# A change to a kernel

A Trainium2 kernel in Tile for eight cores. Each change is traced through the code before it is run; then its result is given, and at the end why.

## The inputs

From the reference program:

~~~python
D_MODEL = 2048
BATCH = 1
SEQ = 512
DEPTH = 1
HEAD_DIM = 64
N_HEADS_A = 16
N_HEADS_B = 16
N_KV_B = 2
REP_B = N_HEADS_B // N_KV_B
D_A = N_HEADS_A * HEAD_DIM
D_B = N_HEADS_B * HEAD_DIM
D_KV_B = N_KV_B * HEAD_DIM
D_MIX = D_A + D_B
IN_COLS = 3 * D_A + D_B + 2 * D_KV_B
N_ALIBI = N_HEADS_A + N_HEADS_B
DILATED_CFG = ((128, 1), (512, 4), (2048, 16))
SWA_WINDOW = 128
BLK = 128
D_FF = -(-(8 * D_MODEL) // (3 * 256)) * 256
EPS = 1e-6
kernel_name = "hybrid_dilated_swa_sink_alibi"
_drawn_inputs = setup_float32
def setup_float32(seed: int = 0) -> dict:
    key = jax.random.key(0)
    ks = jax.random.split(key, 12)
    f32 = jnp.float32
    x = jax.random.normal(ks[0], (BATCH, SEQ, D_MODEL), f32)
    attn_norm = 1.0 + 0.05 * jax.random.normal(ks[1], (DEPTH, D_MODEL), f32)
    w_in = jax.random.normal(ks[2], (DEPTH, D_MODEL, IN_COLS), f32) * D_MODEL ** -0.5
    sinks = 0.5 * jax.random.normal(ks[3], (DEPTH, N_HEADS_B), f32)
    out_norm_a = 1.0 + 0.05 * jax.random.normal(ks[4], (DEPTH, D_A), f32)
    out_norm_b = 1.0 + 0.05 * jax.random.normal(ks[5], (DEPTH, D_B), f32)
    w_out = jax.random.normal(ks[6], (DEPTH, D_MIX, D_MODEL), f32) * D_MIX ** -0.5
    ffn_norm = 1.0 + 0.05 * jax.random.normal(ks[7], (DEPTH, D_MODEL), f32)
    w_gate = jax.random.normal(ks[8], (DEPTH, D_MODEL, D_FF), f32) * D_MODEL ** -0.5
    w_up = jax.random.normal(ks[9], (DEPTH, D_MODEL, D_FF), f32) * D_MODEL ** -0.5
    w_down = jax.random.normal(ks[10], (DEPTH, D_FF, D_MODEL), f32) * D_FF ** -0.5
    final_norm = 1.0 + 0.05 * jax.random.normal(ks[11], (D_MODEL,), f32)
    return {"x": x, "attn_norm": attn_norm, "w_in": w_in, "sinks": sinks,
            "out_norm_a": out_norm_a, "out_norm_b": out_norm_b, "w_out": w_out,
            "ffn_norm": ffn_norm, "w_gate": w_gate, "w_up": w_up, "w_down": w_down,
            "final_norm": final_norm}
def setup_float32(seed=0):
    import zlib
    import numpy as np
    out = dict(_drawn_inputs(seed))
    spreads = {}
    factors = {}
    for name, (base, spread) in spreads.items():
        noise = np.random.default_rng([zlib.crc32(name.encode()), seed]).standard_normal(out[name].shape)
        drawn = base * np.exp(spread * noise) if base else spread * noise
        out[name] = __import__('jax').numpy.asarray(drawn.astype(out[name].dtype))
    for name, factor in factors.items():
        out[name] = (out[name] * factor).astype(out[name].dtype)
    return out
def setup_inputs():
    return {k: jnp.asarray(v).astype(jnp.bfloat16) for k, v in setup_float32(0).items()}
~~~

## The kernel

This version passes the check below.

~~~python
import contextlib
import numpy as np
from concourse import mybir
import concourse.bass as bass
from concourse.masks import make_identity
ALL = ("core_a", "core_b", "hbm")
BF = mybir.dt.bfloat16
F32 = mybir.dt.float32
F32R = mybir.dt.float32r
ACT = mybir.ActivationFunctionType
ALU = mybir.AluOpType
AX = mybir.AxisListType
ET = mybir.EngineType
EPS = 1e-6
NEG = -1e30
D = 2048
def input_shard_spec():
    return {
        "sinks": (None, ALL),
        "out_norm_a": (None, ALL),
        "out_norm_b": (None, ALL),
        "w_out": (None, None, ALL),
        "ffn_norm": (None, ALL),
        "w_gate": (None, None, ALL),
        "w_up": (None, None, ALL),
        "w_down": (None, None, ALL),
        "final_norm": (ALL,),
    }
def tables():
    p = np.arange(128)[:, None]
    j = np.arange(512)[None, :]
    dist = 384 + p - j
    mult = ((dist <= 128).astype(np.float64) + (dist % 4 == 0) + (dist % 16 == 0)) * (dist >= 0)
    lnm = np.where(mult > 0, np.log(np.maximum(mult, 1e-9)), NEG).astype(np.float32)
    idx = np.arange(32, dtype=np.float64)
    s = np.exp2(-8.0 * (idx + 1.0) / 32)
    sa, sb = s[0::2], s[1::2]
    sl = np.stack([[-sa[2 * c], -sa[2 * c + 1], -sb[2 * c], -sb[2 * c + 1]] for c in range(8)])
    return lnm, np.broadcast_to(sl[:, None, :], (8, 128, 4)).astype(np.float32).copy()
def weave(dense, light):
    n, m = len(dense), len(light)
    i = 0
    for j, f in enumerate(light):
        f()
        upto = (j + 1) * n // m
        while i < upto:
            dense[i]()
            i += 1
    while i < n:
        dense[i]()
        i += 1
def kernel(tc, ins, outs):
    nc = tc.nc
    G = [list(range(8))]
    x = ins["x"][0]
    w_in = ins["w_in"][0]
    out = outs[0][0]
    lnm_np, sl_np = tables()
    lnm_d = nc.inline_tensor(lnm_np, name="lnm")
    sl_d = nc.inline_tensor(sl_np, name="slopes")
    def after(later, earlier):
        tc.add_manual_dep(later.ins, earlier.ins.name,
                          mybir.DependencyInfo(mybir.DependencyClass.Sync, mybir.DependencyReason.DATA), reason="order")
    with contextlib.ExitStack() as st:
        st.enter_context(tc.manual_schedule(engines={ET.PE, ET.DVE, ET.Activation, ET.Pool, ET.SP}))
        pool = st.enter_context(tc.sbuf_pool(name="sb", bufs=1))
        rot = st.enter_context(tc.sbuf_pool(name="rot", bufs=3))
        attn_cm = tc.sbuf_pool(name="attn", bufs=1, side="right")
        attn = attn_cm.__enter__()
        psum = st.enter_context(tc.psum_pool(name="ps", bufs=1))
        upl = st.enter_context(tc.sbuf_pool(name="upl", bufs=2))
        early_cm = tc.sbuf_pool(name="early", bufs=1)
        early = early_cm.__enter__()
        nbufs = {"mm": 3, "S": 2, "PT": 2, "po": 1}
        def bank(tag, shape, dt=F32):
            return psum.tile(shape, dt, tag=tag, name=tag, bufs=nbufs[tag])
        GX = pool.tile([128, 4, 8, 260], BF, name="GX")
        G2 = pool.tile([128, 4, 8, 258], BF, name="G2")
        AC = pool.tile([128, 2, 5, 8, 256], BF, name="AC")
        AR = pool.tile([128, 2, 4, 256], BF, name="AR")
        wd = pool.tile([128, 6, 8, 256], BF, name="wd")
        wdf = wd[:].rearrange("p j r f -> p (j r f)")
        acf = AC[:].rearrange("p h j r f -> p (h j r f)")
        xT = wdf[:, 0:8192].rearrange("p (k s) -> p k s", k=16)
        xs = [wdf[:, 8192:10240], wdf[:, 10240:12288], acf[:, 0:2048], acf[:, 2048:4096]]
        wkv = acf[:, 4096:8192].rearrange("p (k c) -> p k c", k=16)
        g2f = G2[:].rearrange("p t r f -> p (t r f)")
        gxf = GX[:].rearrange("p i r f -> p (i r f)")
        cc = st.enter_context(
            tc.collective(replica_groups=G, shared_outs=[t[:] for t in (GX, G2, AC, AR)], sems=26)
        )
        sems = list(cc.sems)
        def bcast(dst, src, pattern, sizes=None):
            sem = sems.pop(0)
            inc = cc.remote_dma_broadcast_einops(dst.bitcast(F32), src.bitcast(F32), remote_sem=sem, repeat=pattern,
                                                 sizes=sizes)
            trig = cc.last_trigger
            cc.wait_inc(sem, inc, acquire=[dst])
            return trig
        xv = x.rearrange("(t p) d -> p t d", p=128)
        wA = [g2f[:, 4128 + 2048 * i:4128 + 2048 * i + 2048].rearrange("p (k c) -> p k c", k=16) for i in range(2)]
        wA.append(acf[:, 16896:18944].rearrange("p (k c) -> p k c", k=16))
        wA.append(acf[:, 10240:12288].rearrange("p (k c) -> p k c", k=16))
        wv = w_in.rearrange("(k p) c -> p k c", p=128)
        gains = early.tile([16, 128], BF, name="gains")
        gain2 = early.tile([4, 128], BF, name="gain2")
        aux = AR[:].rearrange("p h b f -> p (h b f)").bitcast(F32)
        lnm, dist = aux[:, 0:512], aux[:, 512:1024]
        slc = pool.tile([128, 4], F32, name="slc")
        snk = pool.tile([128, 2], BF, name="snk")
        def ld_x(t):
            nc.sync.dma_start(out=xs[t], in_=xv[:, t, :])
        def ld_wa(kc):
            for i in range(3):
                nc.sync.dma_start(out=wA[i][:, 4 * kc:4 * kc + 4, :],
                                  in_=wv[:, 4 * kc:4 * kc + 4, bass.ds(pid * 128 + 1024 * i, 128)])
        nc.scalar.dma_start(out=gains[0:16, :], in_=ins["attn_norm"][0].rearrange("(k p) -> k p", p=128))
        nc.scalar.dma_start(out=gain2[0:1, :], in_=ins["out_norm_a"][:, :])
        nc.scalar.dma_start(out=gain2[1:2, :], in_=ins["out_norm_b"][:, :])
        nc.scalar.dma_start(out=gain2[2:4, :], in_=ins["ffn_norm"][0].rearrange("(k p) -> k p", p=128))
        ld_x(0)
        ld_x(1)
        pid = nc.sync.partition_id()
        ld_wa(0)
        ld_x(2)
        ld_x(3)
        ld_wa(1)
        nc.sync.dma_start(out=slc[:], in_=sl_d[bass.ds(pid, 1), :, :].rearrange("o p f -> (o p) f"))
        nc.sync.dma_start(out=snk[:], in_=ins["sinks"][:, :].to_broadcast([128, 2]))
        ld_wa(2)
        ld_wa(3)
        nc.sync.dma_start(out=lnm[:, 256:512], in_=lnm_d[:, 256:512])
        for kc in range(2):
            nc.sync.dma_start(out=wkv[:, 8 * kc:8 * kc + 8, :], in_=wv[:, 8 * kc:8 * kc + 8, 4096:4352])
        for kc in range(2):
            nc.sync.dma_start(out=wA[3][:, 8 * kc:8 * kc + 8, :],
                              in_=wv[:, 8 * kc:8 * kc + 8, bass.ds(pid * 128 + 3072, 128)])
        nc.sync.dma_start(out=lnm[:, 0:256], in_=lnm_d[:, 0:256])
        wo = pool.tile([128, 16, 256], BF, name="wo")
        xo = pool.tile([128, 4, 256], BF, name="xo")
        gf = pool.tile([128, 256], BF, name="gf")
        def ld_wo(q, gate=None):
            d = nc.sync.dma_start(out=wo[:, 8 * q:8 * q + 8, :],
                                  in_=ins["w_out"][0].rearrange("(k p) c -> p k c", p=128)[:, 8 * q:8 * q + 8, :])
            if gate is not None:
                after(d, gate)
        ld_wo(0)
        wgu = {}
        def ld_up(n, b, gate, p=pool, qs=(0, 1)):
            lo = min(256 * b, 448)
            if (n, b) not in wgu:
                wgu[n, b] = p.tile([128, 16, 256], BF, name=f"{n}{b}", bufs=1)
            for q in qs:
                d = nc.sync.dma_start(out=wgu[n, b][:, 8 * q:8 * q + 8, :],
                                      in_=ins[n][0].rearrange("(k p) c -> p k c", p=128)[:, 8 * q:8 * q + 8, lo:lo + 256])
                after(d, gate)
        warm = pool.tile([128, 512], BF, name="warm")
        nc.vector.memset(warm[:], 0.5)
        idb = pool.tile([128, 128], BF, name="idb")
        make_identity(nc, idb[:])
        idf = pool.tile([128, 128], F32, name="idf")
        make_identity(nc, idf[:])
        onf = pool.tile([128, 128], F32, name="onf")
        nc.vector.memset(onf[:], 1.0)
        onr = pool.tile([128, 128], F32R, name="onr")
        nc.vector.tensor_copy(out=onr[:], in_=onf[:])
        onb = pool.tile([128, 1], BF, name="onb")
        nc.vector.memset(onb[:], 1.0)
        mhalf = pool.tile([128, 4], F32, name="mhalf")
        nc.vector.memset(mhalf[:], -0.5)
        gc = pool.tile([128, 4], F32, name="gc")
        gcb = pool.tile([128, 16], BF, name="gcb")
        gcf = pool.tile([128, 16], F32, name="gcf")
        mhs = pool.tile([128, 1], F32, name="mhs")
        epst = pool.tile([128, 1], F32, name="epst")
        nc.vector.memset(epst[:], EPS)
        def rstd_from(dst, src, n):
            w = int(np.prod(dst.shape[1:]))
            nc.gpsimd.tensor_scalar(out=dst, in0=src, scalar1=1.0 / n, scalar2=EPS, op0=ALU.mult, op1=ALU.add)
            nc.gpsimd.tensor_tensor(out=dst, in0=dst, in1=mhalf[:, 0:w], op=ALU.pow)
        def diag(rstd, n):
            dg = rot.tile([128, n, 128], F32R, name="dg", bufs=2)
            for t in range(n):
                nc.vector.tensor_scalar(out=dg[:, t, :], in0=idf[:], scalar1=rstd[:, t:t + 1], scalar2=None,
                                        op0=ALU.mult)
            return dg
        def bc_diag(dst, dg, n):
            ps = bank("S", [128, 128 * n])
            for t in range(n):
                nc.tensor.matmul(ps[:, t * 128:(t + 1) * 128], onr[:], dg[:, t, :], start=True, stop=True)
            nc.scalar.copy(out=dst, in_=ps[:])
        def bc_rows(dst, rstd, n):
            bc_diag(dst, diag(rstd, n), n)
        nc.gpsimd.iota(dist, pattern=[[-1, 512]], base=384, channel_multiplier=1,
                       allow_small_or_imprecise_dtypes=True)
        mA = [attn.tile([128, 512], F32, name=f"mA{h}") for h in range(2)]
        mB = [attn.tile([128, 256], F32, name=f"mB{h}") for h in range(2)]
        nsk = pool.tile([128, 2], F32, name="nsk")
        LB0 = [attn.tile([128, 129], F32, name=f"LBz{h}") for h in range(2)]
        LB = [[attn.tile([128, 257], F32, name=f"LB{h}{i}") for i in range(2)] for h in range(2)]
        def biases():
            nc.vector.tensor_scalar(out=nsk[:], in0=snk[:], scalar1=-1.0, scalar2=None, op0=ALU.mult)
            for h in range(2):
                nc.vector.tensor_copy(out=LB0[h][:, 128:129], in_=nsk[:, h:h + 1])
                for i in range(2):
                    nc.vector.tensor_copy(out=LB[h][i][:, 256:257], in_=nsk[:, h:h + 1])
                nc.vector.tensor_scalar(out=mB[h][:], in0=dist[:, 256:512], scalar1=slc[:, 2 + h:3 + h], scalar2=None,
                                        op0=ALU.mult)
                nc.gpsimd.affine_select(out=mB[h][:], in_=mB[h][:], compare_op=ALU.is_ge, fill=NEG, base=128,
                                        pattern=[[-1, 256]], channel_multiplier=1)
                nc.gpsimd.affine_select(out=mB[h][:], in_=mB[h][:], compare_op=ALU.is_ge, fill=NEG, base=-1,
                                        pattern=[[1, 256]], channel_multiplier=-1)
        def bias_a(c):
            cs = slice(256 * c, 256 * c + 256)
            for h in range(2):
                nc.vector.scalar_tensor_tensor(out=mA[h][:, cs], in0=dist[:, cs], scalar=slc[:, h:h + 1],
                                               in1=lnm[:, cs], op0=ALU.mult, op1=ALU.add)
        ssq = pool.tile([128, 4, 4], F32, name="ssq")
        rstd1 = pool.tile([128, 4], F32, name="rstd1")
        r1bc = attn.tile([128, 512], F32, name="r1bc")
        qT, kT, vA = [attn.tile([128, 512], BF, name=n) for n in ("qTa", "kTa", "vA")]
        qTb, kTb = [attn.tile([128, 512], BF, name=n) for n in ("qTb", "kTb")]
        vB = attn.tile([128, 256], BF, name="vB")
        acc = {}
        def x_tr(t, kh, act=False, tag="PT"):
            def f():
                tp = bank(tag, [128, 8, 128], BF)
                for k in range(8):
                    nc.tensor.transpose(tp[:, k, :], xs[t][:, (8 * kh + k) * 128:(8 * kh + k + 1) * 128], idb[:])
                if act:
                    for k in range(8):
                        nc.scalar.mul(xT[:, 8 * kh + k, t * 128:(t + 1) * 128], tp[:, k, :],
                                      gcf[:, 8 * kh + k:8 * kh + k + 1])
                    return
                nc.vector.tensor_tensor(out=xT[:, 8 * kh:8 * kh + 8, t * 128:(t + 1) * 128], in0=tp[:],
                                        in1=gcb[:, 8 * kh:8 * kh + 8].unsqueeze(2).to_broadcast([128, 8, 128]),
                                        op=ALU.mult)
            return f
        def x_sq(t, q, n):
            w = D // n
            junk = acf[:, 14848:16896]
            nc.scalar.activation(out=junk[:, 0:w], in_=xs[t][:, q * w:(q + 1) * w], func=ACT.Square,
                                 accum_out=ssq[:, t, q:q + 1])
        def x_rstd(hf, n):
            ts = slice(2 * hf, 2 * hf + 2)
            if n == 1:
                rstd_from(rstd1[:, ts], ssq[:, ts, 0], D)
            else:
                nc.vector.reduce_sum(out=rstd1[:, ts], in_=ssq[:, ts, 0:n], axis=AX.X)
                rstd_from(rstd1[:, ts], rstd1[:, ts], D)
        def qk_a(kc, hf, part=None):
            k0, k1 = {None: (0, 4), 0: (0, 2), 1: (2, 4)}[part]
            def f():
                if kc == 0 and k0 == 0:
                    acc["qk", hf] = bank("mm", [128, 2, 256])
                qk = acc["qk", hf]
                for k in range(4 * kc + k0, 4 * kc + k1):
                    r = xT[:, k, 256 * hf:256 * hf + 256]
                    nc.tensor.matmul(qk[:, 0, :], wA[0][:, k, :], r, start=k == 0, stop=k == 15, skip_group_check=True)
                    nc.tensor.matmul(qk[:, 1, :], wA[1][:, k, :], r, start=False, stop=k == 15, skip_group_check=True)
            return f
        def ev_qk(hf):
            qk = acc["qk", hf]
            hs = slice(256 * hf, 256 * hf + 256)
            nc.vector.scalar_tensor_tensor(out=qT[:, hs], in0=qk[:, 0, :], scalar=0.125, in1=r1bc[:, hs],
                                           op0=ALU.mult, op1=ALU.mult)
            nc.vector.tensor_tensor(out=kT[:, hs], in0=qk[:, 1, :], in1=r1bc[:, hs], op=ALU.mult)
        def v_a(kc, hf, part=None):
            k0, k1 = {None: (0, 4), 0: (0, 2), 1: (2, 4)}[part]
            def f():
                if kc == 0 and k0 == 0:
                    acc["v", hf] = bank("mm", [128, 2, 128])
                v = acc["v", hf]
                for k in range(4 * kc + k0, 4 * kc + k1):
                    for t in range(2):
                        nc.tensor.matmul(v[:, t, :], xT[:, k, 256 * hf + t * 128:256 * hf + (t + 1) * 128],
                                         wA[2][:, k, :], start=(k == 0 and t == 0), stop=k == 15,
                                         skip_group_check=True)
            return f
        def ev_v(hf):
            for t in range(2):
                nc.scalar.mul(vA[:, 256 * hf + t * 128:256 * hf + (t + 1) * 128], acc["v", hf][:, t, :],
                              rstd1[:, 2 * hf + t:2 * hf + t + 1])
        wg = acf[:, 12288:14336].rearrange("p (k i c) -> p k i c", k=16, i=2)
        xg = acf[:, 8192:10240].rearrange("p (k c) -> p k c", k=16)
        KVR = acf[:, 18944:20480].rearrange("p (r f) -> p r f", r=8)
        rg = pool.tile([128, 1], F32, name="rg")
        kk = early.tile([128, 2, 64], BF, name="kk")
        kvs = early.tile([128, 192], BF, name="kvs")
        def kv_prep(kc):
            ks = slice(8 * kc, 8 * kc + 8)
            for i in range(2):
                nc.gpsimd.tensor_copy(out=wg[:, ks, i, :], in_=wkv[:, ks, bass.ds(grp * 64 + 128 * i, 64)])
        def kv_x():
            nc.gpsimd.tensor_copy(out=xg, in_=xT[:, :, bass.ds(tok * 128, 128)])
        def kv_mm(k0):
            def f():
                if k0 == 0:
                    acc["kv"] = bank("mm", [128, 128])
                for k in range(k0, k0 + 8):
                    nc.tensor.matmul(acc["kv"][:], xg[:, k, :], wg[:, k, :, :].rearrange("p a b -> p (a b)"),
                                     start=k == 0, stop=k == 15)
            return f
        def kv_ev():
            p = acc["kv"]
            nc.vector.tensor_scalar(out=kk[:], in0=p[:, 0:64].unsqueeze(1).to_broadcast([128, 2, 64]),
                                    scalar1=rg[:], scalar2=None, op0=ALU.mult)
            nc.scalar.mul(kvs[:, 128:192], p[:, 64:128], rg[:])
        def kv_send():
            tp = bank("PT", [128, 128], BF)
            nc.tensor.transpose(tp[:], kk[:].rearrange("p a b -> p (a b)"), idb[:])
            nc.vector.tensor_copy(out=kvs[:, 0:128], in_=tp[:])
            bcast(KVR, kvs[:], "R p f -> S p R f")
        def kv_recv():
            nc.gpsimd.tensor_copy(out=kTb[:].rearrange("p (t f) -> p t f", t=4), in_=KVR[:, bass.ds(grp * 4, 4), 0:128])
            nc.gpsimd.tensor_copy(out=vB[:].rearrange("p (t f) -> p t f", t=4), in_=KVR[:, bass.ds(grp * 4, 4), 128:192])
        def q_b(c, hf):
            def f():
                hs = slice(256 * hf, 256 * hf + 256)
                if c == 0:
                    acc["qb"] = bank("mm", [128, 256])
                for k in range(4 * c, 4 * c + 4):
                    nc.tensor.matmul(acc["qb"][:], wA[3][:, k, :], xT[:, k, hs], start=k == 0, stop=k == 15)
                if c == 3:
                    nc.vector.scalar_tensor_tensor(out=qTb[:, hs], in0=acc["qb"][:], scalar=0.125, in1=r1bc[:, hs],
                                                   op0=ALU.mult, op1=ALU.mult)
            return f
        trig = {}
        def attention(is_a, hf):
            q, k, v = (qT, kT, vA) if is_a else (qTb, kTb, vB)
            go, gcol = (0, 0) if is_a else (2, 1)
            st8 = {}
            def s1(t):
                def f():
                    k0 = 0 if is_a else max(0, t - 1)
                    nb = t + 1 - k0
                    nk = nb * 128
                    nm = rot.tile([128, 2], F32, name="nm", bufs=4)
                    ss = rot.tile([128, 2], F32, name="ss", bufs=4)
                    sps, Ls, Ps = [], [], []
                    for h in range(2):
                        hp = slice(64 * h, 64 * h + 64)
                        sp = bank("S", [128, 512])
                        nc.tensor.matmul(sp[:, 0:nk], q[hp, t * 128:(t + 1) * 128], k[hp, k0 * 128:k0 * 128 + nk],
                                         start=True, stop=True)
                        sps.append(sp)
                    for h in range(2):
                        if is_a:
                            L = attn.tile([128, 512], F32, name="L", bufs=3)
                            bias, init, ne = mA[h][:, 512 - nk:512], 3e38, nk
                        else:
                            L = LB0[h] if t == 0 else LB[h][t % 2]
                            bias, init, ne = mB[h][:, 256 - nk:256], nsk[:, h:h + 1], nk + 1
                        nc.vector.tensor_tensor_reduce(out=L[:, 0:nk], in0=sps[h][:, 0:nk], in1=bias, scale=-1.0,
                                                       scalar=init, op0=ALU.add, op1=ALU.min,
                                                       accum_out=nm[:, h:h + 1])
                        P = attn.tile([128, 513], BF, name="P", bufs=4)
                        nc.scalar.activation(out=P[:, 0:ne], in_=L[:, 0:ne], func=ACT.Exp, bias=nm[:, h:h + 1],
                                             scale=-1.0, accum_out=ss[:, h:h + 1])
                        Ps.append(P)
                    st8[t] = (k0, nb, nk, Ps, ss)
                return f
            def s1b(t):
                def f():
                    k0, nb, nk, Ps, ss = st8[t]
                    nc.vector.reciprocal(out=ss[:], in_=ss[:])
                    Pns = []
                    for h in range(2):
                        Pn = attn.tile([128, 512], BF, name="Pn", bufs=4)
                        nc.vector.tensor_scalar(out=Pn[:, 0:nk], in0=Ps[h][:, 0:nk], scalar1=ss[:, h:h + 1],
                                                scalar2=None, op0=ALU.mult)
                        Pns.append(Pn)
                    st8[t] = (k0, nb, nk, Pns)
                return f
            def s2(t):
                def f():
                    k0, nb, nk, Ps = st8[t]
                    pt = bank("PT", [128, 2, nk], BF)
                    for h in range(2):
                        for b in range(nb):
                            nc.tensor.transpose(pt[:, h, b * 128:(b + 1) * 128], Ps[h][:, b * 128:(b + 1) * 128], idb[:])
                    pts = attn.tile([128, 2, 512], BF, name="pts", bufs=2)
                    (nc.scalar.copy if t == 3 and is_a else nc.vector.tensor_copy)(out=pts[:, :, 0:nk], in_=pt[:])
                    st8[t] = (k0, nb, pts)
                return f
            def s3(t):
                def f():
                    k0, nb, pts = st8[t]
                    if t % 2 == 0:
                        st8["sq"] = attn.tile([128, 256], BF, name="sq", bufs=2)
                        st8["sd"] = attn.tile([128, 2, 130], BF, name="sd", bufs=4)
                    sq, sd = st8["sq"], st8["sd"]
                    po = bank("po", [128, 128])
                    for h in range(2):
                        hp = slice(64 * h, 64 * h + 64)
                        for b in range(nb):
                            kb = k0 + b
                            vv = (v[:, kb * 128 + 64 * h:kb * 128 + 64 * h + 64] if is_a
                                  else v[:, kb * 64:kb * 64 + 64])
                            nc.tensor.matmul(po[hp, :], vv, pts[:, h, b * 128:(b + 1) * 128], start=b == 0,
                                             stop=b == nb - 1)
                    i = t % 2
                    nc.scalar.activation(out=sq[:, 128 * i:128 * i + 128], in_=po[:], func=ACT.Square)
                    nc.scalar.mul(sd[:, i, 0:128], po[:], gc[:, gcol:gcol + 1])
                return f
            def s4():
                sq, sd = st8["sq"], st8["sd"]
                pq = bank("po", [128, 2])
                for i in range(2):
                    nc.tensor.matmul(pq[:, i:i + 1], sq[:, 128 * i:128 * i + 128], onb[:], start=True, stop=True)
                trig[is_a, hf] = nc.scalar.copy(out=sd[:, :, 128:130].bitcast(F32).rearrange("p t o -> p (t o)"),
                                                in_=pq[:])
                gw = GX[:, go + hf, :, :]
                bcast(gw, sd[:].rearrange("p t f -> p (t f)"), "R p f -> S p R f")
            return {"s1": s1, "s1b": s1b, "s2": s2, "s3": s3, "s4": s4}
        x1 = pool.tile([128, 4, 256], F32, name="x1")
        rab = pool.tile([128, 2, 4], F32, name="rab")
        def w_out(hf):
            st8 = {}
            def part(t, i):
                def f():
                    if i == 1:
                        st8[1, t] = bank("mm", [128, 256])
                    elif t % 2 == 0:
                        st8[0] = bank("mm", [128, 2, 256])
                    dst = st8[1, t][:] if i == 1 else st8[0][:, t % 2, :]
                    for r in range(8):
                        o = 130 * (t % 2)
                        nc.tensor.matmul(dst, GX[:, 2 * i + hf, r, o:o + 128], wo[:, 8 * i + r, :], start=r == 0,
                                         stop=r == 7)
                return f
            def stats(i):
                def f():
                    for t in (2 * hf, 2 * hf + 1):
                        o = 130 * (t % 2) + 128
                        nc.vector.reduce_sum(out=rab[:, i, t:t + 1],
                                             in_=GX[:, 2 * i + hf, :, o:o + 2].bitcast(F32).rearrange("p r o -> p (r o)"), axis=AX.X)
                    ts = slice(2 * hf, 2 * hf + 2)
                    rstd_from(rab[:, i, ts], rab[:, i, ts], 1024)
                return f
            def fin_a(t):
                def f():
                    nc.vector.scalar_tensor_tensor(out=x1[:, t, :], in0=st8[0][:, t % 2, :], scalar=rab[:, 0, t:t + 1],
                                                   in1=xo[:, t, :], op0=ALU.mult, op1=ALU.add)
                return f
            def finx(t):
                def f():
                    x1b = rot.tile([128, 256], BF, name="x1b", bufs=2)
                    nc.vector.scalar_tensor_tensor(out=x1b[:], in0=st8[1, t][:], scalar=rab[:, 1, t:t + 1],
                                                   in1=x1[:, t, :], op0=ALU.mult, op1=ALU.add)
                    st8["x", t] = x1b
                return f
            def fint(t):
                def f():
                    x1b = st8["x", t]
                    s2 = rot.tile([128, 258], BF, name="s2", bufs=4)
                    junk = rot.tile([128, 256], BF, name="junk", bufs=2)
                    nc.scalar.activation(out=junk[:, 0:256], in_=x1b[:], func=ACT.Square,
                                         accum_out=s2[:, 256:258].bitcast(F32))
                    tp = bank("S" if t == 1 else "PT", [128, 256], BF)
                    for c in range(2):
                        nc.tensor.transpose(tp[:, c * 128:(c + 1) * 128], x1b[:, c * 128:(c + 1) * 128], idb[:])
                    for c in range(2):
                        if hf == 0:
                            g = nc.scalar.mul(s2[:, c * 128:(c + 1) * 128], tp[:, c * 128:(c + 1) * 128], gc[:, 2 + c:3 + c])
                        else:
                            g = nc.vector.tensor_scalar(out=s2[:, c * 128:(c + 1) * 128], in0=tp[:, c * 128:(c + 1) * 128],
                                                    scalar1=gc[:, 2 + c:3 + c], scalar2=None, op0=ALU.mult)
                    trig["x1", t] = g
                    bcast(G2[:, t, :, :], s2[:], "R p f -> S p R f")
                return f
            def finr(t):
                nc.vector.scalar_tensor_tensor(out=x1[:, t, :], in0=st8[1, t][:], scalar=rab[:, 1, t:t + 1],
                                               in1=x1[:, t, :], op0=ALU.mult, op1=ALU.add)
            a, b = 2 * hf, 2 * hf + 1
            return {"A": [part(a, 0), part(b, 0)], "SA": stats(0), "FA": [fin_a(a), fin_a(b)], "SB": stats(1),
                    "B": [part(a, 1), part(b, 1)], "X": [finx(a), finx(b)], "T": [fint(a), fint(b)],
                    "R": lambda: (finr(a), finr(b))}
        rstd2 = pool.tile([128, 4], F32, name="rstd2")
        r2bc = pool.tile([128, 2, 256], F32, name="r2bc")
        def up_stats(hf):
            for t in (2 * hf, 2 * hf + 1):
                nc.vector.reduce_sum(out=rstd2[:, t:t + 1],
                                     in_=G2[:, t, :, 256:258].bitcast(F32).rearrange("p r o -> p (r o)"), axis=AX.X)
            ts = slice(2 * hf, 2 * hf + 2)
            rstd_from(rstd2[:, ts], rstd2[:, ts], D)
            box = []
            return (lambda: box.append(diag(rstd2[:, ts], 2))), (lambda: bc_diag(r2bc[:, hf, :], box[0], 2))
        def up(j, hf):
            st8 = {}
            def rhs(k):
                return G2[:, 2 * hf:2 * hf + 2, k // 2, (k % 2) * 128:(k % 2) * 128 + 128]
            def mm(i, k0):
                def f():
                    if i == 0 and k0 == 0:
                        st8["p"] = bank("mm", [128, 2, 256] if j < 5 else [128, 1, 256])
                    lo = 64 if j == 4 else (j % 2) * 128
                    w = wgu["wr"] if j == 5 else wgu[("w_gate", "w_up")[i], j // 2]
                    for k in range(k0, k0 + 8):
                        lw = w[:, k, :] if j == 5 else w[:, k, lo:lo + 128]
                        nc.tensor.matmul(st8["p"][:, i, :].rearrange("p (t f) -> p t f", t=2), lw, rhs(k),
                                         start=k == 0, stop=k == 15)
                return f
            def mt(i, t):
                def f():
                    if t == 0 and i == 0:
                        st8["p"] = bank("mm", [128, 2, 256])
                    for k in range(16):
                        nc.tensor.matmul(st8["p"][:, i, t * 128:t * 128 + 128], wgu[("w_gate", "w_up")[i], 0][:, k, 0:128],
                                         G2[:, t, k // 2, (k % 2) * 128:(k % 2) * 128 + 128], start=k == 0,
                                         stop=k == 15)
                return f
            def fin():
                p = st8["p"]
                n = 128 if j < 5 else 64
                sl = upl.tile([128, 256], BF, name="sl")
                ac = upl.tile([128, 256], BF, name="ac", bufs=3)
                if j < 5:
                    gs = upl.tile([128, 2, 256], F32, name="gs")
                    nc.vector.tensor_tensor(out=gs[:], in0=p[:],
                                            in1=r2bc[:, hf:hf + 1, :].to_broadcast([128, 2, 256]), op=ALU.mult)
                    g, u = gs[:, 0, :], gs[:, 1, :]
                else:
                    gs = upl.tile([128, 2, 256], F32, name="gs")
                    nc.vector.tensor_tensor(out=gs[0:64, 0, :], in0=p[0:64, 0, :], in1=r2bc[0:64, hf, :], op=ALU.mult)
                    nc.vector.tensor_tensor(out=gs[0:64, 1, :], in0=p[64:128, 0, :], in1=r2bc[64:128, hf, :],
                                            op=ALU.mult)
                    g, u = gs[0:64, 0, :], gs[0:64, 1, :]
                nc.scalar.activation(out=sl[0:n], in_=g, func=ACT.Silu)
                nc.vector.tensor_tensor(out=ac[0:n], in0=sl[0:n], in1=u, op=ALU.mult)
                if j < 5:
                    bcast(AC[:, hf, j, :, :], ac[:], "R p f -> S p R f")
                else:
                    bcast(AR[:, hf, :, :], ac[0:64], "R (a b) f -> S (R a) b f", {"a": 16, "b": 4})
            ps = [mm(0, 0), mm(0, 8)] + ([mm(1, 0), mm(1, 8)] if j < 5 else [])
            if (j, hf) == (0, 0):
                ps = [mt(0, 0), mt(1, 0), mt(0, 1), mt(1, 1)]
            return ps + [fin]
        rf = pool.tile([128, 4], F32, name="rf")
        def down(t, hs=(0,)):
            ts = slice((t % 2) * 128, (t % 2) * 128 + 128)
            for h in hs:
                c0, w = ((0, 192), (192, 64))[h] if t == 3 else (0, 256)
                cs = slice(c0, c0 + w)
                pd = bank("mm", [128, w])
                for j in range(5):
                    for r in range(8):
                        nc.tensor.matmul(pd[:], AC[:, t // 2, j, r, ts], wd[:, j, r, cs], start=(j == 0 and r == 0),
                                         stop=False)
                for b in range(4):
                    nc.tensor.matmul(pd[:], AR[:, t // 2, b, ts], wd[:, 5, b, cs], start=False, stop=b == 3)
                x2 = lp.tile([128, w], F32, name=f"x2{w}")
                s3 = lp.tile([128, w + 2], BF, name=f"s3{w}")
                ds, ss = (slice(2, w + 2), slice(0, 2)) if w == 192 else (slice(0, w), slice(w, w + 2))
                nc.vector.tensor_tensor(out=x2[:], in0=pd[:], in1=x1[:, t, cs], op=ALU.add)
                junk = rot.tile([128, 256], BF, name="junk", bufs=2)
                trig["sq", t] = nc.scalar.activation(out=junk[:, 0:w], in_=x2[:], func=ACT.Square,
                                                     accum_out=s3[:, ss].bitcast(F32))
                nc.vector.tensor_tensor(out=s3[:, ds], in0=x2[:], in1=gf[:, cs], op=ALU.mult)
                xr = gxf[:, 2064 * t:2064 * t + (2080 if t == 3 else 2064)].rearrange("p (r f) -> p r f", r=8)
                dst = xr if t < 3 else xr[:, :, 0:194] if h == 0 else xr[:, :, 194:260]
                bcast(dst, s3[:], "R p f -> S p R f")
        def finish(t):
            r = rf[:, t:t + 1]
            if t < 3:
                xr = gxf[:, 2064 * t:2064 * t + 2064].rearrange("p (r f) -> p r f", r=8)
                nc.vector.reduce_sum(out=r, in_=xr[:, :, 256:258].bitcast(F32).rearrange("p r o -> p (r o)"), axis=AX.X)
            else:
                xr = gxf[:, 6192:8272].rearrange("p (r f) -> p r f", r=8)
                xf = gxf[:, 6192:8272].bitcast(F32).rearrange("p (r f) -> p r f", r=8)
                nc.vector.reduce_sum(out=r, in_=xf[:, :, 0:130:129], axis=AX.XY)
            nc.scalar.activation(out=r, in_=r, func=ACT.Sqrt, scale=1.0 / D, bias=epst[:])
            nc.vector.reciprocal(out=r, in_=r)
        def finish_out(t):
            r = rf[:, t:t + 1]
            w = 258 if t < 3 else 260
            xr = gxf[:, 2064 * t:2064 * t + 8 * w].rearrange("p (r f) -> p r f", r=8)
            d = 0 if t < 3 else 2
            n = 1 if t < 3 else 4
            for g in range(n):
                ot = lp.tile([128, 8 // n, 256], BF, name=f"ot{n}", bufs=max(2, n))
                nc.vector.tensor_scalar(out=ot[:], in0=xr[:, 8 // n * g:8 // n * g + 8 // n, d:d + 256], scalar1=r,
                                        scalar2=None, op0=ALU.mult)
                last = nc.sync.dma_start(out=out[t * 128:(t + 1) * 128, 2048 // n * g:2048 // n * g + 2048 // n],
                                         in_=ot[:].rearrange("p r c -> p (r c)"))
            return last
        def dummy(n):
            def f():
                ps = bank("po", [128, 512])
                for _ in range(n):
                    nc.tensor.matmul(ps[:], warm[:, 0:128], warm[:], start=True, stop=True)
            return f
        ppid = nc.gpsimd.partition_id()
        grp = ppid // 4
        tok = ppid % 4
        dummy(6)()
        gps = bank("S", [128, 16], BF)
        nc.tensor.transpose(gps[:], gains[:], idb[0:16, 0:16])
        nc.vector.tensor_copy(out=gcb[:], in_=gps[:])
        nc.vector.tensor_copy(out=gcf[:], in_=gps[:])
        x_tr(0, 0)()
        x_tr(0, 1, True, "S")()
        x_tr(1, 0)()
        x_tr(1, 1, False, "S")()
        x_sq(0, 0, 1)
        x_sq(1, 0, 1)
        qk_a(0, 0)()
        v_a(0, 0)()
        x_rstd(0, 1)
        x_tr(2, 0)()
        x_tr(2, 1, False, "S")()
        x_tr(3, 0, True)()
        x_tr(3, 1, False, "S")()
        x_sq(2, 0, 1)
        gps2 = bank("po", [128, 4], BF)
        nc.tensor.transpose(gps2[:], gain2[:], idb[0:4, 0:4])
        nc.vector.tensor_copy(out=gc[:], in_=gps2[:])
        kv_x()
        dg0 = diag(rstd1[:, 0:2], 2)
        biases()
        qk_a(1, 0)()
        v_a(1, 0)()
        qk_a(0, 1)()
        bc_diag(r1bc[:, 0:256], dg0, 2)
        x_sq(3, 0, 1)
        x_rstd(1, 1)
        qk_a(2, 0)()
        v_a(2, 0)()
        nc.gpsimd.tensor_copy(out=rg[:], in_=rstd1[:, bass.ds(tok, 1)])
        kv_prep(0)
        kv_prep(1)
        qk_a(3, 0)()
        ev_qk(0)
        bias_a(1)
        v_a(3, 0)()
        ev_v(0)
        A = [attention(True, h) for h in range(2)]
        B = [attention(False, h) for h in range(2)]
        w0, w1 = w_out(0), w_out(1)
        def S(X, n, t):
            X[t // 2][n](t)()
        qk_a(1, 1)()
        S(A, "s1", 0)
        qk_a(2, 1, 0)()
        S(A, "s1", 1)
        qk_a(2, 1, 1)()
        S(A, "s1b", 0)
        qk_a(3, 1, 0)()
        S(A, "s2", 0)
        S(A, "s1b", 1)
        kv_mm(0)()
        S(A, "s3", 0)
        S(A, "s2", 1)
        kv_mm(8)()
        kv_ev()
        S(A, "s3", 1)
        qk_a(3, 1, 1)()
        kv_send()
        dg1 = diag(rstd1[:, 2:4], 2)
        q_b(0, 0)()
        A[0]["s4"]()
        ld_wo(1, trig[True, 0])
        nc.sync.dma_start(out=xo[:], in_=xv[:, :, bass.ds(pid * 256, 256)])
        ld_up("w_gate", 0, trig[True, 0])
        q_b(1, 0)()
        bc_diag(r1bc[:, 256:512], dg1, 2)
        bias_a(0)
        q_b(2, 0)()
        q_b(3, 0)()
        kv_recv()
        v_a(0, 1)()
        S(B, "s1", 0)
        v_a(1, 1)()
        S(B, "s1", 1)
        S(B, "s1b", 0)
        v_a(2, 1)()
        v_a(3, 1)()
        S(B, "s2", 0)
        S(B, "s1b", 1)
        q_b(0, 1)()
        S(B, "s3", 0)
        ev_v(1)
        S(B, "s2", 1)
        ev_qk(1)
        q_b(1, 1)()
        S(B, "s3", 1)
        q_b(2, 1)()
        B[0]["s4"]()
        ld_up("w_up", 0, trig[False, 0])
        nc.sync.dma_start(out=gf[:], in_=ins["final_norm"][:].rearrange("(o c) -> o c", o=1).to_broadcast([128, 256]))
        S(A, "s1", 2)
        w0["SA"]()
        w0["A"][0]()
        S(A, "s1", 3)
        w0["A"][1]()
        w0["B"][0]()
        w0["SB"]()
        w0["FA"][0]()
        w0["FA"][1]()
        S(A, "s1b", 2)
        w0["B"][1]()
        w0["X"][0]()
        w0["X"][1]()
        w0["T"][0]()
        q_b(3, 1)()
        w0["T"][1]()
        ld_up("w_gate", 1, trig["x1", 1])
        S(A, "s1b", 3)
        S(A, "s2", 2)
        S(A, "s2", 3)
        S(A, "s3", 2)
        S(B, "s1", 2)
        U = {(j, h): up(j, h) for h in range(2) for j in range(6)}
        u = U[0, 0]
        u[0]()
        S(A, "s3", 3)
        S(B, "s1", 3)
        w0["R"]()
        S(B, "s1b", 2)
        u[1]()
        A[1]["s4"]()
        ld_up("w_up", 1, trig[True, 1])
        us = up_stats(0)
        u[2]()
        S(B, "s2", 2)
        S(B, "s1b", 3)
        u[3]()
        us[0]()
        S(B, "s3", 2)
        S(B, "s2", 3)
        us[1]()
        w1["SA"]()
        w1["A"][0]()
        S(B, "s3", 3)
        nc.scalar.activation(out=mhs[:], in_=onf[:, 0:1], func=ACT.Silu)
        w1["A"][1]()
        B[1]["s4"]()
        u[4]()
        w1["FA"][0]()
        w1["FA"][1]()
        u = U[1, 0]
        u[0]()
        u[1]()
        early_cm.__exit__(None, None, None)
        attn_cm.__exit__(None, None, None)
        lp = st.enter_context(tc.sbuf_pool(name="lp", bufs=2, side="right", reuse_waits="tile"))
        wgu["wr"] = wr = lp.tile([128, 16, 128], BF, name="wr", bufs=1)
        ld_up("w_gate", 2, trig[False, 1], lp)
        ld_up("w_up", 2, trig[False, 1], lp)
        u[2]()
        w1["SB"]()
        u[3]()
        u[4]()
        w1["B"][0]()
        w1["B"][1]()
        w1["X"][0]()
        w1["X"][1]()
        u = U[2, 0]
        u[0]()
        w1["T"][0]()
        w1["T"][1]()
        w1["R"]()
        for f in u[1:]:
            f()
        nc.gpsimd.tensor_copy(out=wr[:, :, 0:64], in_=wgu["w_gate", 2][:, :, 192:256])
        nc.gpsimd.tensor_copy(out=wr[:, :, 64:128], in_=wgu["w_up", 2][:, :, 192:256])
        wdv = ins["w_down"][0].rearrange("(r f) c -> r f c", r=8)
        for r in range(8):
            d = nc.sync.dma_start(out=wd[:, 0:5, r, :], in_=wdv[r, 0:640, :].rearrange("(j p) c -> p j c", p=128))
            after(d, trig["x1", 3])
        for r in range(8):
            d = nc.sync.dma_start(out=wd[16 * r:16 * r + 16, 5, 0:4, :],
                                  in_=wdv[r, 640:704, :].rearrange("(a b) c -> a b c", b=4))
        for j in range(3, 6):
            for f in U[j, 0]:
                f()
            if j == 3:
                us = up_stats(1)
                us[0]()
            if j == 4:
                us[1]()
        for j in range(6):
            for f in U[j, 1]:
                f()
        nc.scalar.activation(out=mhs[:], in_=onf[:, 0:1], func=ACT.Sqrt)
        down(0)
        down(1)
        finish(0)
        finish_out(0)
        down(2)
        finish(1)
        finish_out(1)
        down(3, (0,))
        finish(2)
        down(3, (1,))
        after(finish_out(2), trig["sq", 3])
        finish(3)
        finish_out(3)
~~~

## The check

Each version is built for the chip and then run in the instruction-level simulator with its race detector on. The run must end, and the outputs must be finite and agree with the reference within bounds. A version can fail by a data race, a semaphore race, a deadlock, NaN or inf, wrong values, a read of memory that it has not written, or a refusal by the build. The simulator fills memory that was never written with NaN and refuses most reads of bytes that still belong to an earlier tile. Tile gives a tile its slot at its first write; tiles of one tag take their slots in the order in which the code first writes them, while other ready work may be reordered; a deadlock over slots is found when the kernel is built. The race detector takes semaphore waits and drains, with what follows from them, as order. Queue order serves between TensorE's matmuls and transposes, except in the row-tile case below; on another engine it does not order a compute instruction's write after an earlier compute instruction's read, whatever the distance. It also counts as data races, when nothing orders them, two engines on one PSUM bank and 32-partition quadrant, reads included; two matmuls from different row tiles of one tiling mode into one bank and quadrant; and two Pool instructions in which different Q7 cores both read or both write the same 16 partitions, the cores being counted from each operand's start partition. A wait on an engine's compute instruction covers its earlier compute instructions. Most reads of SBUF or PSUM bytes last written under another tensor's name are refused, padding included.

## Change 1, to the kernel above

~~~diff
--- before.py
+++ after.py
@@ -218,9 +218,14 @@
         ssq = pool.tile([128, 4, 4], F32, name="ssq")
         rstd1 = pool.tile([128, 4], F32, name="rstd1")
         r1bc = attn.tile([128, 512], F32, name="r1bc")
-        qT, kT, vA = [attn.tile([128, 512], BF, name=n) for n in ("qTa", "kTa", "vA")]
-        qTb, kTb = [attn.tile([128, 512], BF, name=n) for n in ("qTb", "kTb")]
-        vB = attn.tile([128, 256], BF, name="vB")
+        qT, kT, qTb = [attn.tile([128, 512], BF, name=n) for n in ("qTa", "kTa", "qTb")]
+        kTb = [attn.tile([128, 512], BF, name=f"kTb{h}") for h in range(2)]
+        vA, vB = [attn.tile([128, 4, 192], BF, name=n) for n in ("vA", "vB")]
+        def zeros():
+            nc.gpsimd.memset(vA[:], 0.0)
+            nc.gpsimd.memset(vB[:], 0.0)
+            nc.gpsimd.memset(kTb[0][64:128, :], 0.0)
+            nc.gpsimd.memset(kTb[1][0:64, :], 0.0)
         acc = {}
         def x_tr(t, kh, act=False, tag="PT"):
             def f():
@@ -279,7 +284,8 @@
             return f
         def ev_v(hf):
             for t in range(2):
-                nc.scalar.mul(vA[:, 256 * hf + t * 128:256 * hf + (t + 1) * 128], acc["v", hf][:, t, :],
+                nc.scalar.mul(vA[:, 2 * hf + t, :].rearrange("p (a b) -> p a b", a=3)[:, 0:3:2, :],
+                              acc["v", hf][:, t, :].rearrange("p (a b) -> p a b", a=2),
                               rstd1[:, 2 * hf + t:2 * hf + t + 1])
         wg = acf[:, 12288:14336].rearrange("p (k i c) -> p k i c", k=16, i=2)
         xg = acf[:, 8192:10240].rearrange("p (k c) -> p k c", k=16)
@@ -311,9 +317,14 @@
             nc.tensor.transpose(tp[:], kk[:].rearrange("p a b -> p (a b)"), idb[:])
             nc.vector.tensor_copy(out=kvs[:, 0:128], in_=tp[:])
             bcast(KVR, kvs[:], "R p f -> S p R f")
-        def kv_recv():
-            nc.gpsimd.tensor_copy(out=kTb[:].rearrange("p (t f) -> p t f", t=4), in_=KVR[:, bass.ds(grp * 4, 4), 0:128])
-            nc.gpsimd.tensor_copy(out=vB[:].rearrange("p (t f) -> p t f", t=4), in_=KVR[:, bass.ds(grp * 4, 4), 128:192])
+        def kv_recv(hf):
+            ts = slice(2 * hf, 2 * hf + 2)
+            src = KVR[:, bass.ds(grp * 4 + 2 * hf, 2), :]
+            for h in range(2):
+                hp = slice(64 * h, 64 * h + 64)
+                nc.gpsimd.tensor_copy(out=kTb[h][hp, :].rearrange("p (t f) -> p t f", t=4)[:, ts, :],
+                                      in_=src[hp, :, 0:128])
+            nc.gpsimd.tensor_copy(out=vB[:, ts, 64:128], in_=src[:, :, 128:192])
         def q_b(c, hf):
             def f():
                 hs = slice(256 * hf, 256 * hf + 256)
@@ -341,8 +352,9 @@
                     for h in range(2):
                         hp = slice(64 * h, 64 * h + 64)
                         sp = bank("S", [128, 512])
-                        nc.tensor.matmul(sp[:, 0:nk], q[hp, t * 128:(t + 1) * 128], k[hp, k0 * 128:k0 * 128 + nk],
-                                         start=True, stop=True)
+                        ks = slice(k0 * 128, k0 * 128 + nk)
+                        lq, rk = (q[hp], k[hp, ks]) if is_a else (q[:], k[h][:, ks])
+                        nc.tensor.matmul(sp[:, 0:nk], lq[:, t * 128:(t + 1) * 128], rk, start=True, stop=True)
                         sps.append(sp)
                     for h in range(2):
                         if is_a:
@@ -391,14 +403,15 @@
                         st8["sd"] = attn.tile([128, 2, 130], BF, name="sd", bufs=4)
                     sq, sd = st8["sq"], st8["sd"]
                     po = bank("po", [128, 128])
+                    tiled = is_a and t == 3
                     for h in range(2):
-                        hp = slice(64 * h, 64 * h + 64)
+                        hp = slice(64 * h, 64 * h + 64) if tiled else slice(0, 128)
+                        o = (128 if tiled else 64) * h if is_a else 64 - 64 * h
+                        w = 64 if tiled else 128
                         for b in range(nb):
-                            kb = k0 + b
-                            vv = (v[:, kb * 128 + 64 * h:kb * 128 + 64 * h + 64] if is_a
-                                  else v[:, kb * 64:kb * 64 + 64])
-                            nc.tensor.matmul(po[hp, :], vv, pts[:, h, b * 128:(b + 1) * 128], start=b == 0,
-                                             stop=b == nb - 1)
+                            nc.tensor.matmul(po[hp, :], v[:, k0 + b, o:o + w], pts[:, h, b * 128:(b + 1) * 128],
+                                             start=b == 0 and (tiled or h == 0),
+                                             stop=b == nb - 1 and (tiled or h == 1))
                     i = t % 2
                     nc.scalar.activation(out=sq[:, 128 * i:128 * i + 128], in_=po[:], func=ACT.Square)
                     nc.scalar.mul(sd[:, i, 0:128], po[:], gc[:, gcol:gcol + 1])
@@ -540,7 +553,7 @@
         def down(t, hs=(0,)):
             ts = slice((t % 2) * 128, (t % 2) * 128 + 128)
             for h in hs:
-                c0, w = ((0, 192), (192, 64))[h] if t == 3 else (0, 256)
+                c0, w = ((0, 160), (160, 96))[h] if t == 3 else (0, 256)
                 cs = slice(c0, c0 + w)
                 pd = bank("mm", [128, w])
                 for j in range(5):
@@ -551,14 +564,14 @@
                     nc.tensor.matmul(pd[:], AR[:, t // 2, b, ts], wd[:, 5, b, cs], start=False, stop=b == 3)
                 x2 = lp.tile([128, w], F32, name=f"x2{w}")
                 s3 = lp.tile([128, w + 2], BF, name=f"s3{w}")
-                ds, ss = (slice(2, w + 2), slice(0, 2)) if w == 192 else (slice(0, w), slice(w, w + 2))
+                ds, ss = (slice(2, w + 2), slice(0, 2)) if w == 160 else (slice(0, w), slice(w, w + 2))
                 nc.vector.tensor_tensor(out=x2[:], in0=pd[:], in1=x1[:, t, cs], op=ALU.add)
                 junk = rot.tile([128, 256], BF, name="junk", bufs=2)
                 trig["sq", t] = nc.scalar.activation(out=junk[:, 0:w], in_=x2[:], func=ACT.Square,
                                                      accum_out=s3[:, ss].bitcast(F32))
                 nc.vector.tensor_tensor(out=s3[:, ds], in0=x2[:], in1=gf[:, cs], op=ALU.mult)
                 xr = gxf[:, 2064 * t:2064 * t + (2080 if t == 3 else 2064)].rearrange("p (r f) -> p r f", r=8)
-                dst = xr if t < 3 else xr[:, :, 0:194] if h == 0 else xr[:, :, 194:260]
+                dst = xr if t < 3 else xr[:, :, 0:162] if h == 0 else xr[:, :, 162:260]
                 bcast(dst, s3[:], "R p f -> S p R f")
         def finish(t):
             r = rf[:, t:t + 1]
@@ -592,6 +605,7 @@
             return f
         ppid = nc.gpsimd.partition_id()
         grp = ppid // 4
+        zeros()
         tok = ppid % 4
         dummy(6)()
         gps = bank("S", [128, 16], BF)
@@ -667,7 +681,8 @@
         bias_a(0)
         q_b(2, 0)()
         q_b(3, 0)()
-        kv_recv()
+        kv_recv(0)
+        kv_recv(1)
         v_a(0, 1)()
         S(B, "s1", 0)
         v_a(1, 1)()
@@ -700,13 +715,13 @@
         S(A, "s1b", 2)
         w0["B"][1]()
         w0["X"][0]()
+        S(A, "s1b", 3)
         w0["X"][1]()
         w0["T"][0]()
         q_b(3, 1)()
+        S(A, "s2", 2)
         w0["T"][1]()
         ld_up("w_gate", 1, trig["x1", 1])
-        S(A, "s1b", 3)
-        S(A, "s2", 2)
         S(A, "s2", 3)
         S(A, "s3", 2)
         S(B, "s1", 2)
~~~

### Trace

1. Hunks in order.
 - `qTa`, `kTa`, `qTb` stay [128,512]. `kTb` becomes two [128,512] tiles, `vA` and `vB` become [128,4,192], and new `zeros()` issues four Pool memsets. Pool `attn`.
 - `ev_v` writes columns 0:64 and 128:192 of `vA[:, t]`.
 - `kv_recv(hf)` issues three Pool copies per half, two of them on 64 partitions.
 - `s1`: for B, full 128-row matmuls with `k[h]`. PSUM tag `S`.
 - `s3`: 128-column matmuls accumulating both heads in `po`, except A at t=3.
 - `down`: split 192/64 becomes 160/96; new lp tile names, new `dst` bounds.
 - `zeros()` is called after `grp`; `kv_recv` is called twice; `s1b` of A3 and `s2` of A2 move earlier.

2. Values in A's `s3`. `vA` per block is [v0 | 0 | v1]. For h=0, `o`=0 and w=128 gives [v0,0]; for h=1, `o`=64 gives [0,v1]. At t=0, nb=1: the h=0 matmul starts, the h=1 matmul stops. At t=2, nb=3: six matmuls, start only at h=0 b=0, stop only at h=1 b=2. The start clears one bank over all four quadrants and later matmuls add. At t=3, `o`=0 and 128 with w=64, each head writing its own 64 output partitions with its own start. Rows 0:64 hold head 0 and rows 64:128 head 1, as before. Values close.

3. Values in B. `vB` is [0 | v | 0]. h=0 takes `o`=64, giving [v,0]; h=1 takes `o`=0, giving [0,v]. `kk` holds k twice, so the transposed KVR rows 0:64 and 64:128 both hold k. `kTb[0]` has k in rows 0:64 and zeros below; `kTb[1]` the reverse. A 128-row product with the full `qTb` leaves just the matching head's 64 terms. Every byte read is written under its own name: the zero parts by `zeros()`, the rest by `kv_recv`. Closed by the two `kTb` memsets and the copies on `hp`.

4. `ev_v` shapes. The output view `a=3` sliced `0:3:2` is [128,2,64]; the input `a=2` is [128,2,64]. This is ScalarE reading PSUM and writing SBUF in bf16, which is legal. The Pool memset of `vA` precedes it, and Tile orders that write-after-write pair across engines through the tile.

5. PSUM. B's two score matmuls now use the whole array, each in its own `S` bank. A keeps row tiles 0 and 64, again with one bank per head, since each calls `bank("S", ...)`. In `po` the matmuls use all rows, so no pair of different row tiles shares a bank. Closes.

6. `down` at t=3. h=0: `s3` is 162 wide, sum in 0:2, data in 2:162, destination 0:162. h=1: 98 wide, data 0:96, sum 96:98, destination 162:260. The second sum lands at 162+96=258, fp32 index 129. `finish` reads `xf[:, :, 0:130:129]`, indices 0 and 129. `finish_out` reads 2:258: 160 then 96 values in order. Bounds 162 and 260 are even, so the F32 bitcast holds. The number of `bcast` calls is unchanged, so the 26 semaphores still match.

7. Moves. `S(A, "s1b", 3)` follows `s1` of t=3, and `S(A, "s2", 2)` follows `s1b` of t=2. At `s1b` of t=3 the four `Pn` bufs hold t=2's two and t=3's two. No later B `s1b` comes before both A `s2` calls, so no slot cycle appears. `P` has four bufs, taken by A2 and A3 before B2's `s1`, whose predecessors' readers (`s1b`) are already issued. `PT` has two bufs: A2's `s2` between `T[0]` and `T[1]` takes a bank whose evacuation is issued at once. No deadlock.

8. Space. `attn` grows by 2560 bytes. With 32-byte padding: `pool` 155840, `rot` 6528, `upl` 6656, `early` 1152, `attn` 43456, in all 213632; before it was 211072. The Trainium skill's SBUF page gives about 208 KiB usable, 212992 if taken as exact. The sum is 640 above that. Much of it is padding: about 950 bytes comes from odd rows and tiny tiles, and without it the total is under the line. The limit is stated only as approximate and the allocator's exact packing is not printed, so a build refusal is possible but not established.

9. Pool neighbours, first group. In `zeros()` the order is `vA[:]`, `vB[:]`, `kTb[0][64:128, :]`, `kTb[1][0:64, :]`. Are these safe between Q7 cores? The check counts cores from each operand's start partition. For `vB[:]` core 4 writes partitions 64 to 79. For `kTb[0][64:128, :]` core 0 starts at partition 64 and writes 64 to 79. Two different cores thus both write one group of 16 partitions. The Trainium skill's GPSIMD page says consecutive Pool instructions are no barrier between cores, and a wait on the producer's completion is needed. The two memsets touch different tiles, so no tile dependency produces a wait. Nothing printed orders them.

10. Pool neighbours, second group. `kv_recv(0)` copies `kTb[0][0:64]` (cores 0–3 on partitions 0 to 63), then `kTb[1][64:128]` from `src[64:128]` (cores 0–3 on 64 to 127), then `vB[:, ts, 64:128]` on all partitions (core 4 on 64 to 79). Core 0 and core 4 both read KVR rows 64 to 79 and both write those partitions. The outputs are distinct tiles and the reads are read-after-read, so no dependency edge comes from either. `kv_recv(1)` repeats the pattern: its copy into `kTb[1][64:128]` follows the full-width `vB` copy of half 0 with the cores swapped. No wait from a data dependency intervenes.

11. Would the rule need the same bytes? Its wording names the same 16 partitions and includes two reads, which no byte conflict between values would require. On that wording the pair in step 9 qualifies even though the tiles differ. If the detector compared bytes, the KVR reads touch columns 0:128 and 128:192, and no new pair would overlap. Before the change the Pool compute instructions written out here start at partition 0 with all 128 partitions, so core and partition always agreed. Operands starting at 64 are new here.

12. Weighing. Arithmetic, PSUM groups, splits and slots close. The Pool memsets and copies starting at partition 64, beside full-width neighbours, meet the check's Pool clause on every schedule if no wait is added between them, first in `zeros()`. The space total is a second, less certain risk, which would come earlier as a build refusal. A pass remains if Tile adds waits between such Pool instructions or the clause compares bytes. The forecast is a data race between Pool cores.

Verdict before the run: it fails with a data race (chance of passing: 30 in 100).

### Result

The version was refused by the build.

~~~text
ValueError: Not enough space for pool "early" with 1.125 kb per partition, max_allocated=0 in MemoryType.SB. There was 0.34375 kb per partition left
Pool allocated at kernel.py:84
~~~

## Trying a fix

Step 8's space risk is the fault: with its 2560 more bytes in `attn`, "early" needs 1152 bytes (1.125 kb) and finds 352 (0.34375 kb), 800 short. A repair must free that; `warm` can share `xT`. The pairs of steps 9 and 10 are removed too.

~~~diff
--- before.py
+++ after.py
@@ -155,6 +155,10 @@
                                       in_=ins[n][0].rearrange("(k p) c -> p k c", p=128)[:, 8 * q:8 * q + 8, lo:lo + 256])
                 after(d, gate)
-        warm = pool.tile([128, 512], BF, name="warm")
-        nc.vector.memset(warm[:], 0.5)
+        warm = xT[:, 0, :]
+        nc.vector.memset(warm, 0.5)
+        hm = pool.tile([128, 2], F32, name="hm")
+        nc.vector.memset(hm[:], 0.0)
+        nc.vector.memset(hm[0:64, 0:1], 1.0)
+        nc.vector.memset(hm[64:128, 1:2], 1.0)
         idb = pool.tile([128, 128], BF, name="idb")
         make_identity(nc, idb[:])
@@ -225,6 +229,4 @@
             nc.gpsimd.memset(vA[:], 0.0)
             nc.gpsimd.memset(vB[:], 0.0)
-            nc.gpsimd.memset(kTb[0][64:128, :], 0.0)
-            nc.gpsimd.memset(kTb[1][0:64, :], 0.0)
         acc = {}
         def x_tr(t, kh, act=False, tag="PT"):
@@ -322,7 +324,6 @@
             src = KVR[:, bass.ds(grp * 4 + 2 * hf, 2), :]
             for h in range(2):
-                hp = slice(64 * h, 64 * h + 64)
-                nc.gpsimd.tensor_copy(out=kTb[h][hp, :].rearrange("p (t f) -> p t f", t=4)[:, ts, :],
-                                      in_=src[hp, :, 0:128])
+                nc.gpsimd.tensor_scalar(out=kTb[h][:].rearrange("p (t f) -> p t f", t=4)[:, ts, :],
+                                        in0=src[:, :, 0:128], scalar1=hm[:, h:h + 1], scalar2=None, op0=ALU.mult)
             nc.gpsimd.tensor_copy(out=vB[:, ts, 64:128], in_=src[:, :, 128:192])
         def q_b(c, hf):
@@ -602,5 +603,5 @@
                 ps = bank("po", [128, 512])
                 for _ in range(n):
-                    nc.tensor.matmul(ps[:], warm[:, 0:128], warm[:], start=True, stop=True)
+                    nc.tensor.matmul(ps[:], warm[:, 0:128], warm[:, 0:512], start=True, stop=True)
             return f
         ppid = nc.gpsimd.partition_id()
~~~

Dropping the `warm` tile frees 1024 bytes and `hm` takes 32 padded, so 1344 are left for the 1152 of "early". `dummy(6)` precedes the transposes on TensorE, and Tile orders the overwriting of `xT` after it. Masked full-width copies keep Q7 cores aligned and write the zeros themselves. The risks are the pointer scalar on Pool and a fault that the build refusal hid; both weigh less than the closed arithmetic. Chance of passing: 78 in 100.

The patched version passed the check.

The run confirms that the pools fit and the outputs hold; the patched version was not run on a chip. The patch cures the fault: 352 + 1024 - 32 leaves 1344 bytes, 192 beyond the 1152 needed. It gives up the separate `warm` tile, so `x_tr` into those bytes waits for `dummy(6)`, and the half-width `kTb` copies and memsets. The pass of the patched version does not prove the need of the Pool hunks.

## Why change 1 failed

The slots of all pools open together (for each tag its `bufs` times its largest tile) must fit in one partition's usable bytes, each slot padded to 32 bytes. The Trainium skill's SBUF page gives the size as about 208 KiB. Before the change the sum left 1760 bytes to spare, and that margin protected these lines. The limit that the refusal implies is 212832, which is 160 below the 212992 of step 8; what takes those 160 is not shown.

On a chip. The build refuses this version, so no program exists and nothing reaches a chip.

The trace in hindsight. Step 8 had the cause and let it go. Its 213632 recounts correctly and lies above its own limit. It then argued that without "about 950 bytes" of padding the total is under the line. The padding is what the allocator charges, so it cannot be subtracted; the unpadded sum decides nothing. A total above the page's figure should have been the finding.

Step 12 then ranked it below the Pool pairs, though step 12 said itself that a build refusal comes earlier.

Steps 9 and 10 counted the cores rightly. The refusal came before any run, so it does not show that the check would report those pairs "on every schedule", and the patched version no longer has operands starting at 64 in these Pool instructions.

To carry over. When a change widens or adds tiles or buffers in a pool that is open beside others, add up all open pools, for each tag its largest tile, padded to 32 bytes per partition and counted once for each of its `bufs`. Treat a sum above the usable size as a refusal, and never subtract the padding to bring it under.
